# A change to a kernel

A Trainium2 kernel in Tile for eight cores. Each change is traced through the code before it is run; then its result is given, and at the end why.

## The inputs

From the reference program:

~~~python
D_MODEL = 2048
BATCH = 1
SEQ = 256
DEPTH = 1
MIX_WIDTH = D_MODEL
RWKV_HEAD_DIM = 64
RWKV_WIDTH = MIX_WIDTH // 2
RWKV_HEADS = RWKV_WIDTH // RWKV_HEAD_DIM
DECAY_LORA = 64
AAA_LORA = 64
GATE_LORA = 160
DIFF_HEAD_DIM = 64
DIFF_V_DIM = 2 * DIFF_HEAD_DIM
DIFF_WIDTH = MIX_WIDTH // 2
DIFF_HEADS = DIFF_WIDTH // DIFF_V_DIM
DIFF_QK_WIDTH = 2 * DIFF_HEADS * DIFF_HEAD_DIM
Q_BLOCK = 128
ROPE_THETA = 10000.0
D_FF = ((8 * D_MODEL // 3 + 255) // 256) * 256
N_BRANCHES = 2
NORM_EPS = 1e-6
RWKV_GN_EPS = 64e-5
SUBLN_EPS = 1e-5
RWKV_SEG_SIZES = (RWKV_WIDTH, RWKV_WIDTH, RWKV_WIDTH, DECAY_LORA, DECAY_LORA, AAA_LORA, AAA_LORA, GATE_LORA)
RWKV_COLS = sum(RWKV_SEG_SIZES)
DIFF_COLS = 2 * DIFF_QK_WIDTH + DIFF_WIDTH
GATE_COLS = N_BRANCHES * D_MODEL
IN_COLS = RWKV_COLS + DIFF_COLS + GATE_COLS
kernel_name = 'hybrid_rwkv7_diffattn_macaron_encoder'
~~~

The reference program's inputs, by name, type and shape, before any split over the cores:

~~~text
x: bfloat16 [1, 256, 2048]
ffn1_pre_g: bfloat16 [1, 2048]
ffn1_w_gu: bfloat16 [1, 2048, 11264]
ffn1_w_down: bfloat16 [1, 5632, 2048]
ffn1_post_g: bfloat16 [1, 2048]
mix_pre_g: bfloat16 [1, 2048]
w_in: bfloat16 [1, 2048, 10656]
mu_prev: bfloat16 [1, 3488]
mu_next: bfloat16 [1, 3488]
w0: bfloat16 [1, 2, 1024]
w_up: bfloat16 [1, 2, 64, 1024]
a0: bfloat16 [1, 2, 1024]
a_up: bfloat16 [1, 2, 64, 1024]
g_up: bfloat16 [1, 160, 1024]
k_k: bfloat16 [1, 1024]
k_a: bfloat16 [1, 1024]
r_k: bfloat16 [1, 16, 64]
gn_w: bfloat16 [1, 1024]
gn_b: bfloat16 [1, 1024]
lambda_q1: bfloat16 [1, 64]
lambda_k1: bfloat16 [1, 64]
lambda_q2: bfloat16 [1, 64]
lambda_k2: bfloat16 [1, 64]
subln_g: bfloat16 [1, 128]
w_branch_a: bfloat16 [1, 1024, 2048]
w_branch_b: bfloat16 [1, 1024, 2048]
w_out: bfloat16 [1, 2048, 2048]
mix_post_g: bfloat16 [1, 2048]
ffn2_pre_g: bfloat16 [1, 2048]
ffn2_w_gu: bfloat16 [1, 2048, 11264]
ffn2_w_down: bfloat16 [1, 5632, 2048]
ffn2_post_g: bfloat16 [1, 2048]
~~~

## The kernel

This version passes the check below. Parts that the changes do not touch are left out, as marked.

~~~python
import math
import numpy as np
import ml_dtypes
import concourse.bass as bass
import concourse.tile as tile
from concourse import mybir
from concourse.expressions import smin
BF = mybir.dt.bfloat16
F32 = mybir.dt.float32
A = mybir.AluOpType
AF = mybir.ActivationFunctionType
G8 = [list(range(8))]
DFF = 5632
FC = 704
RW = 3488
TH = math.exp(-0.5)
def input_shard_spec():
    c8 = ("core_a", "core_b", "hbm")
    return {
        "ffn1_w_down": (None, c8, None),
        "ffn2_w_down": (None, c8, None),
        "w_out": (None, c8, None),
# ... lines 23 to 34 left out
    }
def _bf(a):
    return np.ascontiguousarray(a.astype(ml_dtypes.bfloat16))
def _consts():
    p = np.arange(128)
    ident = np.eye(128)
    ones = np.full((128, 128), 1.0 / 2048)
    e16 = (p[:, None] % 16 == np.arange(16)[None, :]).astype(np.float64)
    early = _bf(np.concatenate([ident, ones, e16], 1))
    hblk = (p[:, None] // 64 == p[None, :] // 64).astype(np.float64)
    cen = np.eye(128) - hblk / 64
    perm = np.zeros((128, 128))
    for m in range(128):
        if m % 64 < 32:
            perm[m + 32, m] = -1
        else:
            perm[m - 32, m] = 1
    half = 32
    inv = (10000.0 ** (-np.arange(half, dtype=np.float32) / half)).astype(np.float32)
    ang = np.arange(256, dtype=np.float32)[None, :] * inv[p % 32][:, None]
    cos, sin = np.cos(ang), np.sin(ang)
    hs, s = p // 64, p % 64
    t64 = np.arange(64)
    smask = []
    for d in range(2):
        q = np.arange(128)
        ht, t = q // 64, q % 64
        same = hs[:, None] == ht[None, :]
        strict = (s[:, None] < t[None, :]) if d == 0 else (s[:, None] > t[None, :])
        incl = (s[:, None] <= t64[None, :]) if d == 0 else (s[:, None] >= t64[None, :])
        smask += [same & strict, incl, same & strict, incl]
    smask = np.concatenate([m.astype(np.float64) for m in smask], 1)
    lev = []
    for d in range(2):
        q = np.arange(128)
        ht, t = q // 64, q % 64
        same = hs[:, None] == ht[None, :]
        for l in range(6):
            b = 1 << l
            blk = (s[:, None] // (2 * b)) == (t[None, :] // (2 * b))
            so, to = (s[:, None] // b) % 2, (t[None, :] // b) % 2
            m = same & blk & ((so == 0) & (to == 1) if d == 0 else (so == 1) & (to == 0))
            lev.append(m.astype(np.float64))
    lev = np.concatenate(lev, 1)
    rst = np.ones((128, 1)) * (np.arange(260) % 65 != 0)[None, :]
    late = _bf(np.concatenate([hblk, cen, perm, cos, sin, smask, lev, rst], 1))
    return early, late
K = 1024
SPAN = {
    "early": (544, 0, 14), "rowsA": (256, 0, 0), "rowsP": (256, 0, 0), "gp": (64, 0, 0), "gv": (384, 0, 14), "onesf": (512, 0, 0),
    "xt0": (4 * K, 0, 0), "xt1": (4 * K, 0, 0), "xo": (4 * K, 0, 1), "xg": (8 * K, 0, 0), "junk": (4 * K, 0, 0),
    "R1": (K, 0, 1), "hres0": (K, 0, 14), "hres1": (K, 0, 14), "hm1": (3 * K, 0, 12), "lnr": (K, 0, 0),
    "wgu1": (44 * K, 0, 1), "wdn1": (20 * K, 0, 1),
    "wl": (2 * K, 0, 3), "wkk": (4 * K, 0, 3), "wr": (4 * K, 0, 3), "wv": (4 * K, 0, 3),
    "wq2": (4 * K, 0, 5), "wk2": (4 * K, 0, 5), "wv2": (4 * K, 0, 5), "wga": (8 * K, 0, 8), "wgb": (8 * K, 0, 8),
    "wba": (4 * K, 0, 8), "wbb": (4 * K, 0, 8), "wo": (8 * K, 0, 9),
    "rowsB": (256, 0, 3), "bv": (128, 0, 8), "wup": (512, 0, 4), "aup": (512, 0, 4),
    "gup": (K, 0, 8), "lamt": (512, 0, 3), "nlam": (32, 3, 8),
# ... lines 93 to 128 left out
    "scN": (2 * K, 5, 6),
    "mgr": (4 * K, 5, 6),
    "mg": (4 * K, 5, 7),
    "NL0": (2 * K, 5, 6),
    "sgg": (2 * K, 4, 8),
    "bs": (K, 4, 7),
    "wz": (K, 0, 14),
    "fa0": (4 * K, 13, 14), "fa1": (4 * K, 13, 14),
}
def _place(order):
    placed, off = [], {}
    for n in order:
        b, s, e = SPAN[n]
# ... lines 142 to 144 left out
        while moved:
            moved = False
            for po, pb, ps, pe in placed:
                if ps <= e and s <= pe and po < o + b and o < po + pb:
                    o = po + pb
                    moved = True
        placed.append((o, b, s, e))
        off[n] = o
    return off, max(p[0] + p[1] for p in placed)
def _pack():
    rng = np.random.default_rng(0)
    names = sorted(SPAN, key=lambda n: (-SPAN[n][0], SPAN[n][1]))
    best = _place(names)
    rank = {n: i for i, n in enumerate(names)}
    for _ in range(120):
        r2 = {n: rank[n] + rng.normal() * 8 for n in names}
        cand = _place(sorted(names, key=lambda n: r2[n]))
        if cand[1] < best[1]:
            best, rank = cand, r2
    return best
def kernel(tc, ins, outs):
    nc = tc.nc
    V, S, T, GP, SY = nc.vector, nc.scalar, nc.tensor, nc.gpsimd, nc.sync
    out = outs[0]
    early_np, late_np = _consts()
    early_d = nc.inline_tensor(early_np, name="c_early")
    late_d = nc.inline_tensor(late_np, name="c_late")
    pid = SY.partition_id()
    offs, _ = _pack()
    with tc.sbuf_pool(name="per", bufs=1) as per, tc.sbuf_pool(name="wk", bufs=2) as wk, tc.psum_pool(
        name="ps", bufs=8
    ) as pp:
        def bank(dtype=F32, ring="bk"):
            n = 512 if dtype == F32 else 1024
            return pp.tile([128, n], dtype, name=ring, tag=ring, bufs={"bk": 5, "fl": 2, "gt": 1}[ring])
        def behind(i_, dep, sync=False):
            if dep is not None:
                tc.add_manual_dep(
                    i_.ins,
                    dep.ins.name,
                    mybir.DependencyInfo(
                        mybir.DependencyClass.Sync if sync else mybir.DependencyClass.NoSync, mybir.DependencyReason.DATA
                    ),
                    reason="order",
                )
            return i_
        def tl(shape, dtype, name, at=None):
            return per.tile(shape, dtype, name=name, offset=offs[at or name])
        def wt(shape, dtype, tag, bufs=None):
            kw = {} if bufs is None else {"bufs": bufs}
            return wk.tile(shape, dtype, name=tag, tag=tag, **kw)
        S.preload_act_table_set("natural_log_exp_and_others")
        wz = per.tile([128, 512], BF, name="wz", offset=offs["wz"])
        V.memset(wz[:], 0.0)
        def warm(n, dep=None):
            pt = bank(ring="fl")
            i_ = dep
            for _ in range(n):
                i_ = behind(T.matmul(pt[:], wz[:, 0:128], wz[:], start=True, stop=True), i_)
            return i_
        warm(10)
        chain = []
        def wload(o, i, ahead=4):
            ins_ = SY.dma_start(out=o, in_=i)
            if len(chain) >= ahead:
                tc.add_manual_dep(
                    ins_.ins,
                    chain[-ahead].ins.name,
                    mybir.DependencyInfo(mybir.DependencyClass.Sync, mybir.DependencyReason.DATA),
                    reason="load pacing",
                )
            chain.append(ins_)
            return ins_
        x2 = ins["x"][0]
        xt = [tl([128, 2048], BF, f"xt{h}") for h in range(2)]
        for cc in range(2):
            for h in range(2):
                cs_ = slice(cc * 1024, (cc + 1) * 1024)
                SY.dma_start(out=xt[h][:, cs_], in_=x2[h * 128 : (h + 1) * 128, cs_])
        early = tl([128, 272], BF, "early")
        S.dma_start(out=early[:], in_=early_d[:])
        ident, ones, e16 = early[:, 0:128], early[:, 128:256], early[:, 256:272]
        rowsA = tl([96, 128], BF, "rowsA")
        rowsP = tl([16, 128], BF, "rowsP")
        S.dma_start(out=rowsP[:], in_=ins["ffn1_pre_g"][0].rearrange("(c p) -> c p", p=128))
        GP.memset(rowsA[0:16, :], 0.0)
        for i, n in enumerate(["", "ffn1_post_g", "mix_pre_g", "mix_post_g", "ffn2_pre_g", "ffn2_post_g"]):
            if i == 0:
                continue
            GP.dma_start(
                out=rowsA[i * 16 : (i + 1) * 16, :], in_=ins[n][0].rearrange("(c p) -> c p", p=128)
            )
        def load_gu(nm, tname, after=None):
            w = ins[nm][0]
            wt_ = tl([128, 16, 1408], BF, tname)
            for lo_, hi_ in ((0, 384), (384, 704)):
                up = min(hi_, 640)
                for k in range(0, 16, 4):
                    i_ = wload(
                        wt_[:, k : k + 4, lo_:hi_],
                        w[k * 128 : (k + 4) * 128, bass.ds(pid * FC + lo_, hi_ - lo_)].rearrange("(k p) c -> p k c", p=128),
                    )
                    if after is not None and k == 0:
                        hold(i_, after)
                    wload(
                        wt_[:, k : k + 4, 768 + lo_ : 768 + up],
                        w[k * 128 : (k + 4) * 128, bass.ds(pid * FC + DFF + lo_, up - lo_)].rearrange("(k p) c -> p k c", p=128),
                    )
            for k in range(0, 16, 8):
                wload(
                    wt_[:, k : k + 8, 704:768],
                    w[k * 128 : (k + 8) * 128, bass.ds(pid * FC + DFF + 640, 64)].rearrange("(k p) c -> p k c", p=128),
                )
            return wt_
        def load_gu2(afters):
            w = ins["ffn2_w_gu"][0]
            tiles = []
            for q in range(4):
                t = tl([128, 4, 1408], BF, f"wgu2{q}")
                for n_, (lo_, c0, cn) in enumerate(((0, 0, 704), (768, DFF, 640), (704, DFF + 640, 64))):
                    i_ = wload(
                        t[:, :, lo_ : lo_ + cn],
                        w[q * 512 : (q + 1) * 512, bass.ds(pid * FC + c0, cn)].rearrange("(k p) c -> p k c", p=128),
                        2,
                    )
                    if n_ == 0:
                        hold(i_, afters[q])
                tiles.append(t)
            return tiles
        wd5 = tl([128, 2048], BF, "wd5")
        GP.memset(wd5[64:128, :], 0.0)
        def load_dn(nm, tname, after=None):
            w = ins[nm][0]
            wd = tl([128, 5, 2048], BF, tname)
            for k in range(5):
                i_ = wload(wd[:, k, :], w[k * 128 : (k + 1) * 128, :])
                if after is not None and k == 0:
                    hold(i_, after)
            wload(wd5[0:64, :], w[640:704, :])
            return [wd[:, k, :] for k in range(5)] + [wd5[:]]
        def hold(i_, after):
            tc.add_manual_dep(
                i_.ins,
                after.ins.name,
                mybir.DependencyInfo(mybir.DependencyClass.Sync, mybir.DependencyReason.DATA),
                reason="load held back",
            )
        wgu1 = load_gu("ffn1_w_gu", "wgu1")
        xo = tl([32, 2048], BF, "xo")
        for h in range(2):
            wload(xo[h * 16 : (h + 1) * 16, :], x2[bass.ds(pid * 16 + h * 128, 16), :])
        wdn1 = load_dn("ffn1_w_down", "wdn1")
        win = ins["w_in"][0]
        def wcols(tag, start, n, after=None):
            w_ = tl([128, 16, n], BF, tag)
            for k in range(0, 16, 8):
                i_ = wload(
                    w_[:, k : k + 8, :],
                    win[k * 128 : (k + 8) * 128, bass.ds(start, n)].rearrange("(k p) c -> p k c", p=128),
                )
                if after is not None and k == 0:
                    hold(i_, after)
            return w_
        lstart = smin(pid * 64, pid * 32 + 128)
        wl = wcols("wl", lstart + 3072, 64)
        late = tl([128, late_np.shape[1]], BF, "late")
# ... lines 311 to 316 left out
        def lmask(d, l):
            o = 896 + 768 + (d * 6 + l) * 128
            return late[:, o : o + 128]
# ... lines 320 to 329 left out
        GP.dma_start(out=rowsB[6:8, :], in_=ins["w0"][0])
        GP.dma_start(out=rowsB[8:10, :], in_=ins["a0"][0])
        for i, n in enumerate(["k_k", "k_a"]):
            GP.dma_start(out=rowsB[10 + i : 11 + i, :], in_=ins[n][:, :])
        GP.dma_start(out=rowsB[12:13, :], in_=ins["r_k"].rearrange("o h n -> o (h n)"))
# ... lines 335 to 340 left out
        GP.dma_start(out=wup[:], in_=ins["w_up"][0].rearrange("d r c -> r d c"))
        GP.dma_start(out=aup[:], in_=ins["a_up"][0].rearrange("d r c -> r d c"))
        GP.dma_start(out=gup[0:32, 0:3, :], in_=ins["g_up"][0, 0:96, :].rearrange("(s r) c -> r s c", r=32))
        GP.dma_start(out=gup[:, 3, :], in_=ins["g_up"][0, 96:160, :])
# ... lines 345 to 347 left out
        onesf = tl([128, 128], F32, "onesf")
# ... lines 349 to 353 left out
        def gb(i, n):
            return gv[:, i * 16 : (i + 1) * 16].unsqueeze(2).to_broadcast([128, 16, n])
        xg = tl([128, 16, 256], BF, "xg")
        for b in range(4):
            pt = bank(BF)
            for j in range(4):
                c = b * 4 + j
                for h in range(2):
                    T.transpose(
                        pt[:, j * 256 + h * 128 : j * 256 + h * 128 + 128], xt[h][:, c * 128 : (c + 1) * 128], ident
                    )
            for j in range(4):
                c = b * 4 + j
                if b % 2 == 0:
                    V.tensor_scalar(xg[:, c, :], pt[:, j * 256 : (j + 1) * 256], gp[:, c : c + 1], None, A.mult)
                else:
                    S.activation(xg[:, c, :], pt[:, j * 256 : (j + 1) * 256], AF.Copy, scale=gp[:, c : c + 1])
        R1 = tl([128, 256], F32, "R1")
        pr1 = bank()
        junk = tl([128, 2048], BF, "junk")
        for h in range(2):
            ss = wt([128, 1], F32, "ss")
            S.activation(junk[:], xt[h][:], AF.Square, accum_out=ss[:])
            dg = wt([128, 128], F32, "dg")
            V.tensor_scalar(dg[:], ident, ss[:], None, A.mult)
            T.matmul(pr1[:, h * 128 : (h + 1) * 128], onesf[:], dg[:], start=True, stop=True)
        lnr = tl([128, 256], F32, "lnr")
        S.activation(lnr[:], pr1[:, 0:256], AF.Ln, bias=1e-6)
        S.activation(R1[:], lnr[:], AF.Exp, scale=-0.5)
        def glu_tile(hm, slot, n, gps, ups, R, rem=False):
            P = 64 if rem else 128
            e = wt([128, n], F32, "g_e")
            if R is not None:
                t = wt([128, n], F32, "g_t")
                V.tensor_tensor(t[0:P, :], gps, R[0:P, :], A.mult)
                src = t[0:P, :]
            else:
                src = gps
            S.activation(e[0:P, :], src, AF.Exp, scale=-1.0)
            S.activation(e[0:P, :], e[0:P, :], AF.Ln, bias=1.0)
            S.activation(e[0:P, :], e[0:P, :], AF.Exp, scale=-1.0)
            s_ = wt([128, n], F32, "g_s")
            V.tensor_tensor(s_[0:P, :], src, e[0:P, :], A.mult)
            if R is not None:
                GP.tensor_tensor(s_[0:P, :], s_[0:P, :], R[0:P, :], A.mult)
            V.tensor_tensor(hm[0:P, slot, :], ups, s_[0:P, :], A.mult)
        def evac(n, send, pb):
            if n % 2 == 0:
                S.copy(send[:, n * 512 : (n + 1) * 512], pb[:])
            else:
                V.tensor_copy(send[:, n * 512 : (n + 1) * 512], pb[:])
        def down_outer(hm, off, wd, send):
            pbs = [bank() for _ in range(4)]
            for n in range(4):
                for k in range(5):
                    T.matmul(
                        pbs[n][:], hm[:, k, off : off + 128], wd[k][:, n * 512 : (n + 1) * 512], start=(k == 0), stop=False
                    )
            for n in range(4):
                T.matmul(pbs[n][:], hm[:, 5, off : off + 128], wd[5][:, n * 512 : (n + 1) * 512], start=False, stop=True)
                evac(n, send, pbs[n])
            yield
        down_last = []
        def down(hm, off, wd, send, nk=6):
            for n in range(4):
                pb = bank()
                for k in range(nk):
                    i_ = T.matmul(
                        pb[:],
                        hm[:, k, off : off + 128],
                        wd[k][:, n * 512 : (n + 1) * 512],
                        start=(k == 0),
                        stop=(k == nk - 1),
                    )
                down_last.append(i_)
                evac(n, send, pb)
                yield
        def run(g, n=100):
            for _ in range(n):
                if next(g, "end") == "end":
                    return
        def a2a(dst, src, stream):
            with tc.collective(replica_groups=G8, shared_outs=[dst], sems=1, stream=stream) as cc:
                inc = cc.remote_dma_broadcast_einops(dst, src, remote_sem=cc.sems[0], rearrange="R (S p) f -> S (R p) f")
                cc.wait_inc(cc.sems[0], inc, acquire=[dst])
        def ag(dst, src, stream):
            with tc.collective(replica_groups=G8, shared_outs=[dst], sems=1, stream=stream) as cc:
                inc = cc.remote_dma_broadcast_einops(dst, src, remote_sem=cc.sems[0], repeat="R p f -> S p R f")
                cc.wait_inc(cc.sems[0], inc, acquire=[dst])
        def rstd_from(ps, n, lnscale, eps, add):
            l_ = wt([128, n], F32, f"ln{n}")
            S.activation(l_[:], ps, AF.Ln, bias=eps, scale=lnscale)
            r_ = wt([128, n], F32, f"rs{n}")
            S.activation(r_[:], l_[:], AF.Exp, scale=-0.5, bias=add)
            return r_
        def colsum16(sq, res):
            pb = bank()
            for c in range(16):
                i_ = T.matmul(pb[:, 0:16], ones, sq[:, c, :], start=(c == 0), stop=(c == 15))
            res.append(i_)
            return pb
        def boundary(h, recv, gpost, gpre, add, res):
            pb = bank()
            for c in range(16):
                i_ = T.matmul(pb[:, c * 16 : (c + 1) * 16], recv[:, c * 128 : (c + 1) * 128], e16, start=True, stop=True)
            res.append(i_)
            f = pb[:, 0:256].rearrange("p (c t) -> p c t", t=16)
            sq = wt([128, 16, 16], BF, "b_sq")
            S.activation(sq[:], f, AF.Square)
            t1 = wt([128, 16, 16], F32, "b_t1")
            V.tensor_tensor(t1[:], f, gb(gpost, 16), A.mult)
            yield
            pc = colsum16(sq, res)
            r_ = rstd_from(pc[:, 0:16], 16, 1.0, 1e-6, add)
            V.tensor_tensor(t1[:], t1[:], r_[:].unsqueeze(1).to_broadcast([128, 16, 16]), A.mult)
            if gpre is None:
                hj = wt([128, 2, 16, 8], BF, "hj")
                V.tensor_tensor(
                    hj[:].rearrange("p j t c -> p c j t"),
                    hres[h][:].rearrange("p (c j) t -> p c j t", j=2),
                    t1[:].rearrange("p (c j) t -> p c j t", j=2),
                    A.add,
                )
                res.append(hj)
                return
            V.tensor_tensor(hres[h][:], hres[h][:], t1[:], A.add)
            sq2 = wt([128, 16, 16], BF, "b_sq")
            S.activation(sq2[:], hres[h][:], AF.Square)
            t2 = wt([128, 16, 16], F32, "b_t2")
            V.tensor_tensor(t2[:], hres[h][:], gb(gpre, 16), A.mult)
            yield
            pc2 = colsum16(sq2, res)
            r2 = rstd_from(pc2[:, 0:16], 16, 1.0, 1e-6, 0.0)
            u = wt([128, 16, 16], BF, "b_u")
            V.tensor_tensor(u[:], t2[:], r2[:].unsqueeze(1).to_broadcast([128, 16, 16]), A.mult)
            res.append(u)
            yield
        LNH = math.log(0.5)
        uall = [None, None]
        def exchange(d0, d1, sends, gpost, gpre, add, sfx, w=0, follow=None, loads=None):
            run(d0)
            rv = [tl([128, 2048], BF, f"recv{sfx}{h}") for h in range(2)]
            a2a(rv[0][:], sends[0][:], "h0")
            res = [[], []]
            b0, b1 = (boundary(h, rv[h], gpost, gpre, add, res[h]) for h in range(2))
            def gather(h):
                ua = tl([128, 8, 256], BF, f"uall{sfx}{h}")
                ag(ua[:], res[h][3][:].rearrange("p c t -> p (c t)"), f"h{h}")
                uall[h] = ua
            if gpre is None:
                run(d1, 4)
                run(b0)
                store(0, res[0][-1])
                run(d1)
                a2a(rv[1][:], sends[1][:], "h1")
                run(b1)
                store(1, res[1][-1])
                return
            run(d1, 1)
            if loads is not None:
                loads[0](down_last[-1])
            run(d1)
            a2a(rv[1][:], sends[1][:], "h1")
            run(b0, 1)
            if loads is not None:
                loads[1](res[0][0])
            run(b0, 1)
            run(b1, 1)
            run(b0)
            gather(0)
            run(b1)
            gather(1)
            warm(w, res[0][2])
            if follow is not None:
                i_ = follow()
                if loads is not None:
                    loads[2](i_)
        def store(h, hj):
            pt = bank(BF)
            for j in range(2):
                T.transpose(pt[:, j * 128 : (j + 1) * 128], hj[:, j].rearrange("p t c -> p (t c)"), ident)
            fo = wt([128, 256], BF, "fo")
            V.tensor_copy(fo[:], pt[:, 0:256])
            fa = tl([128, 8, 256], BF, f"fa{h}")
            ag(fa[:], fo[:], f"h{h}")
            o_ = out[0, h * 128 : (h + 1) * 128, :].rearrange("(r t) (c f) -> (t c) r f", t=16, f=256)
            for k in range(2):
                (S if k and h else SY).dma_start(out=o_[k * 64 : (k + 1) * 64], in_=fa[k * 64 : (k + 1) * 64])
        def urhs(h, c):
            return uall[h][:].rearrange("p r (c t) -> p r c t", t=16)[:, :, c, :]
        hm1 = tl([128, 6, 256], BF, "hm1")
        GP.memset(hm1[64:128, 5, :], 0.0)
        pbs = [bank() for _ in range(3)]
        for c in range(16):
            for i in range(3):
                T.matmul(
                    pbs[i][:, 0:256], wgu1[:, c, i * 128 : (i + 1) * 128], xg[:, c, :], start=(c == 0), stop=(c == 15),
                    skip_group_check=True,
                )
                T.matmul(
                    pbs[i][:, 256:512], wgu1[:, c, 768 + i * 128 : 768 + (i + 1) * 128], xg[:, c, :], start=False,
                    stop=(c == 15), skip_group_check=True,
                )
        for i in range(3):
            glu_tile(hm1, i, 256, pbs[i][:, 0:256], pbs[i][:, 256:512], R1)
        for i in range(3, 5):
            pb = bank()
            for g in range(2):
                for c in range(16):
                    o = g * 768 + i * 128
                    T.matmul(
                        pb[:, g * 256 : (g + 1) * 256], wgu1[:, c, o : o + 128], xg[:, c, :], start=(c == 0), stop=(c == 15)
                    )
            glu_tile(hm1, i, 256, pb[:, 0:256], pb[:, 256:512], R1)
        pb = bank()
        for c in range(16):
            T.matmul(pb[:, 0:256], wgu1[:, c, 640:768], xg[:, c, :], start=(c == 0), stop=(c == 15))
        glu_tile(hm1, 5, 256, pb[0:64, 0:256], pb[64:128, 0:256], R1, rem=True)
        pva = bank(BF)
        T.transpose(pva[:, 0:96], rowsA[:], ident[0:96, 0:96])
        gv = tl([128, 96], F32, "gv")
        V.tensor_copy(gv[:], pva[:, 0:96])
        hres = [tl([128, 16, 16], F32, f"hres{h}") for h in range(2)]
        pxo = bank(BF)
        for c in range(16):
            T.transpose(pxo[:, c * 32 : (c + 1) * 32], xo[:, c * 128 : (c + 1) * 128], ident[0:32, 0:32])
        for h in range(2):
            V.tensor_copy(
                hres[h][:], pxo[:, 0:512].rearrange("p (c t) -> p c t", t=32)[:, :, h * 16 : (h + 1) * 16]
            )
        def half(w_, o, h, dep=None):
            for c in range(16):
                i_ = T.matmul(o[:, h * 128 : (h + 1) * 128], w_[:, c, :], urhs(h, c), start=(c == 0), stop=(c == 15))
                behind(i_, dep)
            return i_
        late_w = {}
        def load_v(dep):
            late_w["v"] = wcols("wv", pid * 128 + 2048, 128, dep)
        def load_q(dep):
            late_w["q"] = wcols("wq2", pid * 128 + RW, 128, dep)
        def load_rest(dep):
            hold(wload(late[:], late_d[:]), dep)
            late_w["k2"] = wcols("wk2", pid * 128 + RW + 1024, 128, dep)
        plo = bank()
        def proj0():
            return half(wl, plo[0:64, 0:256], 0)
        sends = [tl([128, 2048], BF, f"send{h}") for h in range(2)]
# ... lines 601 to 612 left out
        def col(i, P=128):
            return bv[0:P, i : i + 1]
# ... lines 615 to 621 left out
        V.scalar_tensor_tensor(nlam[:], le[:, 1:2], -0.2, le[:, 0:1], A.add, A.subtract)
        def proj(w_, o, dep=None):
            for h in range(2):
                half(w_, o, h, dep)
        def shift(ps, P, ci, pi, ni, name, dst):
            t = tl([P, 256], F32, name)
            S.activation(t[:], ps, AF.Copy, scale=col(ci, P))
            V.scalar_tensor_tensor(t[:, 1:256], ps[:, 0:255], col(pi, P), t[:, 1:256], A.mult, A.add)
            V.scalar_tensor_tensor(dst[:, 0:255], ps[:, 1:256], col(ni, P), t[:, 0:255], A.mult, A.add)
            GP.tensor_copy(dst[:, 255:256], t[:, 255:256])
        def flat(ap):
            return ap.rearrange("p n c -> p (n c)")
        def c4(ap):
            return ap.rearrange("p (c t) -> p c t", t=64)
        wv, wq2 = late_w["v"], late_w["q"]
        pk_, prr, pvv, pqk, pv2 = bank(), bank(), bank(), bank(ring="fl"), bank(ring="fl")
        first = ((wl, plo[0:64, 0:256]), (wkk, pk_[:, 0:256]), (wr, prr[:, 0:256]), (wv, pvv[:, 0:256]))
        for w_, o in first[1:]:
# ... lines 640 to 642 left out
        wk2 = late_w["k2"]
# ... lines 644 to 649 left out
        for w_, o in first[2:]:
# ... lines 651 to 668 left out
        def bdt(name, n):
            t = tl([128, n, 128], BF, name)
            GP.memset(t[0:64, :, 64:128], 0.0)
            GP.memset(t[64:128, :, 0:64], 0.0)
            return t
# ... lines 674 to 678 left out
        vT = tl([128, 4, 128], BF, "vT")
        def transposed(src, dst, n, dep=None):
            pt = bank(BF)
            for i in range(n):
                T.transpose(pt[:, i * 128 : (i + 1) * 128], src[:, i, :], ident)
            behind(S.copy(flat(dst[:]), pt[:, 0 : n * 128]), dep)
        def tables(name, dep):
            return behind(S.preload_act_table_set(name), dep)
        t_exp = tables("exp_and_others", kn_i)
# ... lines 688 to 690 left out
        wv2 = wcols("wv2", pid * 128 + RW + 2048, 128, lo_in)
        wga = wcols("wga", pid * 256 + RW + 3072, 256)
        wgb = wcols("wgb", pid * 256 + RW + 3072 + 2048, 256)
        wba = tl([128, 8, 256], BF, "wba")
        wbb = tl([128, 8, 256], BF, "wbb")
        wload(wbb[:], ins["w_branch_b"][0].rearrange("(k p) c -> p k c", p=128))
        wload(wba[:], ins["w_branch_a"][0].rearrange("(k p) c -> p k c", p=128))
        wo = tl([128, 2, 2048], BF, "wo")
        for k in range(2):
            wload(wo[:, k, :], ins["w_out"][0][k * 128 : (k + 1) * 128, :])
        hp = tc.high_priority()
        hp.__enter__()
# ... lines 703 to 706 left out
            T.matmul(pz[:, d * 256 : (d + 1) * 256], wup[:, d, :], thw[:, d * 256 : (d + 1) * 256], start=True, stop=True)
        for d in range(2):
            pa_i = T.matmul(pa[:, d * 256 : (d + 1) * 256], aup[:, d, :], lo[:, 2 + d, :], start=True, stop=True)
        hp.__exit__(None, None, None)
        rawq, rawk, v2 = tl([128, 256], BF, "rawq"), tl([128, 256], BF, "rawk"), tl([128, 256], BF, "v2")
        half(wq2, pqk[:, 0:256], 1)
        proj(wk2, pqk[:, 256:512], pa_i)
        S.copy(rawq[:], pqk[:, 0:256])
        S.copy(rawk[:], pqk[:, 256:512])
        proj(wv2, pv2[:, 0:256], pa_i)
        S.copy(v2[:], pv2[:, 0:256])
        hp = tc.high_priority()
        hp.__enter__()
        for d in range(2):
            behind(S.activation(sg[:, d, :], pz[:, d * 256 : (d + 1) * 256], AF.Tanh, scale=-0.5, bias=col(22 + d)), t_exp)
        for d in range(2):
            behind(S.activation(aa[:, d, :], pa[:, d * 256 : (d + 1) * 256], AF.Tanh, scale=-0.5, bias=col(24 + d)), t_exp)
        cb = tl([128, 8, 65], F32, "cb")
        sw = tl([128, 8, 65], F32, "sw")
        GP.memset(sw[:, :, 0:1], 0.0)
        for d in range(2):
            V.tensor_scalar(sw[:, d * 4 : d * 4 + 4, 1:65], c4(sg[:, d, :]), -1.0, 1.0, A.mult, A.add)
# ... lines 729 to 733 left out
        LN2 = math.log(2.0)
        S.activation(ea[:, 0:4], cx[:, 0:4], AF.Exp, scale=-TH / 2, bias=LN2)
        S.activation(eb[:, 0:4], cm[:, 0:4], AF.Exp, scale=TH / 2)
        S.activation(er[:, 0:4], cm[:, 0:4], AF.Exp, scale=-TH / 2)
# ... lines 738 to 742 left out
        def bd_mul(eng, dst, a, b):
            for hh in range(2):
                sl = slice(hh * 64, hh * 64 + 64)
                eng.tensor_tensor(dst[sl, :, hh * 64 : hh * 64 + 64], a[sl], b[sl], A.mult)
# ... lines 747 to 760 left out
        NL = [tl([128, 8, 128], BF, f"NL{l}") for l in range(0, 6)]
        Pm, Tm = tl([128, 8, 128], BF, "Pm0"), tl([128, 8, 128], BF, "Tm0")
        GS = [slice(0, 4), slice(4, 8)]
        def b4(ap):
            return ap.unsqueeze(1).to_broadcast([128, 4, 128])
# ... lines 766 to 786 left out
        RA = tl([128, 8, 128], BF, "RA")
        def mg_scores(q):
            pt = bank()
            for j in range(2):
                i, o = q * 2 + j, j * 256
                T.matmul(pt[:, o : o + 64], bez[:, i, :], rho[:, i, :], start=True, stop=True)
                T.matmul(pt[:, o + 64 : o + 192], kaz[:, i, :], alz[:, i, :], start=True, stop=True)
                T.matmul(pt[:, o + 192 : o + 256], kaz[:, i, :], rho[:, i, :], start=True, stop=True)
            S.copy(flat(raw[:, q * 2 : q * 2 + 2]), pt[:])
        def mg_mask(d):
            GP.tensor_tensor(
                mg_[:, GS[d]], raw[:, GS[d]], smask[d][:, 128:384].unsqueeze(1).to_broadcast([128, 4, 256]), A.mult
            )
        def mv(g):
            pt = bank()
            for j in range(4):
                i = g * 4 + j
                T.matmul(pt[:, j * 128 : (j + 1) * 128], mg_[:, i, 64:192], vT[:, i % 4, :], start=True, stop=True)
            S.copy(flat(RA[:, GS[g]]), pt[:])
# ... lines 806 to 875 left out
        def y_step(l, g, Tm):
            py = bank()
            for j in range(4):
                i = g * 4 + j
                T.matmul(py[:, j * 128 : (j + 1) * 128], NL[l][:, i, :], Tm[:, i, :], start=True, stop=True)
            Y = wt([128, 4, 128], BF, f"Y{g}", 1)
            S.copy(flat(Y[:]), py[:])
            return Y
# ... lines 884 to 924 left out
        pt = bank()
# ... lines 926 to 933 left out
        pt = bank()
# ... lines 935 to 969 left out
        for n_, (c, l_, r_) in enumerate(mm):
# ... lines 971 to 998 left out
        V.tensor_tensor(yt[:], pcn[:, 0:256], gg[:], A.mult)
        rg = rstd_from(psq[:, 0:256], 256, 1.0 / 64, 64e-5, 0.0)
        V.tensor_tensor(yt[:], yt[:], rg[:], A.mult)
        ya = tl([128, 256], BF, "ya")
        V.tensor_tensor(ya[:], yt[:], bon[:], A.add)
        hp.__exit__(None, None, None)
        gts = []
        for nm, w_ in (("a", wga), ("b", wgb)):
            pgt = bank(ring="gt")
            for n in range(2):
                proj(w_[:, :, n * 128 : (n + 1) * 128], pgt[:, n * 256 : (n + 1) * 256])
            e = tl([128, 512], F32, f"gt{nm}")
            S.activation(e[:], pgt[:], AF.Exp, scale=-1.0)
            S.activation(e[:], e[:], AF.Ln, bias=1.0)
            S.activation(e[:], e[:], AF.Exp, scale=-1.0)
            gts.append(e)
        yaall = tl([128, 8, 256], BF, "yaall")
        ag(yaall[:], ya[:], "h1")
        mg = []
        for w_, y_, g_ in ((wbb, yball, gts[1]), (wba, yaall, gts[0])):
            pm_ = bank()
            for n in range(2):
                for r in range(8):
                    branch_i = T.matmul(
                        pm_[:, n * 256 : (n + 1) * 256], w_[:, r, n * 128 : (n + 1) * 128], y_[:, r, :],
                        start=(r == 0), stop=(r == 7),
                    )
            V.tensor_tensor(g_[:], pm_[:], g_[:], A.mult)
            mg.append(g_)
        wdn2 = load_dn("ffn2_w_down", "wdn2", after=branch_i)
        mT = tl([128, 2, 256], BF, "mT")
        V.tensor_tensor(mT[:].rearrange("p n t -> p (n t)"), mg[0][:], mg[1][:], A.add)
        def ffn2(h, send):
            hm = hm1[:, :, h * 128 : (h + 1) * 128]
            for i in range(5):
                pb = bank(ring="fl")
                for g in range(2):
                    for c in range(16):
                        o = g * 768 + i * 128
                        T.matmul(
                            pb[:, g * 128 : (g + 1) * 128], wgu2[c // 4][:, c % 4, o : o + 128], urhs(h, c), start=(c == 0),
                            stop=(c == 15),
                        )
                glu_tile(hm, i, 128, pb[:, 0:128], pb[:, 128:256], None)
                yield
            pb = bank(ring="fl")
            for c in range(16):
                T.matmul(pb[:, 0:128], wgu2[c // 4][:, c % 4, 640:768], urhs(h, c), start=(c == 0), stop=(c == 15))
            glu_tile(hm, 5, 128, pb[0:64, 0:128], pb[64:128, 0:128], None, rem=True)
            yield from (down, down_outer)[h](hm, 0, wdn2, send)
        fsends = [tl([128, 2048], BF, f"sendf{h}") for h in range(2)]
        ff = [ffn2(h, fsends[h]) for h in range(2)]
        sends = [tl([128, 2048], BF, f"sendm{h}") for h in range(2)]
        exchange(
            *[down(mT, h * 128, [wo[:, k, :] for k in range(2)], sends[h], 2) for h in range(2)], sends, 3, 4, 0.0, "m", 7, lambda: run(ff[0], 1)
        )
        exchange(*ff, fsends, 5, None, LNH, "f")
~~~

## The check

Each version is built for the chip and then run in the instruction-level simulator with its race detector on. The run must end, and the outputs must be finite and agree with the reference within bounds. A version can fail by a data race, a semaphore race, a deadlock, NaN or inf, wrong values, a read of memory that it has not written, or a refusal by the build. The simulator fills memory that was never written with NaN and refuses most reads of bytes that still belong to an earlier tile. Tile gives a tile its slot at its first write; tiles of one tag take their slots in the order in which the code first writes them, while other ready work may be reordered; a deadlock over slots is found when the kernel is built.

## Change 1, to the kernel above

~~~diff
--- before.py
+++ after.py
@@ -78,7 +78,12 @@
     lev = np.concatenate(lev, 1)
     rst = np.ones((128, 1)) * (np.arange(260) % 65 != 0)[None, :]
     late = _bf(np.concatenate([hblk, cen, perm, cos, sin, smask, lev, rst], 1))
-    return early, late
+    m = np.arange(128)
+    pick = [(p[:, None] % 16 == m[None, :] // 8) & (m[None, :] % 8 == c) for c in range(8)]
+    same8 = (p[:, None] // 8 == m[None, :] // 8) / 2048.0
+    spread = (p[:, None] == m[None, :] % 8).astype(np.float64)
+    fin = _bf(np.concatenate([q.astype(np.float64) for q in pick] + [same8, spread], 1))
+    return early, late, fin
 K = 1024
 SPAN = {
     "early": (544, 0, 14), "rowsA": (256, 0, 0), "rowsP": (256, 0, 0), "gp": (64, 0, 0), "gv": (384, 0, 14), "onesf": (512, 0, 0),
@@ -132,6 +137,7 @@
     "NL0": (2 * K, 5, 6),
     "sgg": (2 * K, 4, 8),
     "bs": (K, 4, 7),
+    "fin": (2560, 10, 14), "g8": (512, 10, 14), "gfin": (512, 10, 14), "identf": (512, 10, 14), "blkf": (512, 10, 14), "hT0": (K, 10, 14), "hT1": (K, 10, 14),
     "wz": (K, 0, 14),
     "fa0": (4 * K, 13, 14), "fa1": (4 * K, 13, 14),
 }
@@ -166,9 +172,10 @@
     nc = tc.nc
     V, S, T, GP, SY = nc.vector, nc.scalar, nc.tensor, nc.gpsimd, nc.sync
     out = outs[0]
-    early_np, late_np = _consts()
+    early_np, late_np, fin_np = _consts()
     early_d = nc.inline_tensor(early_np, name="c_early")
     late_d = nc.inline_tensor(late_np, name="c_late")
+    fin_d = nc.inline_tensor(fin_np, name="c_fin")
     pid = SY.partition_id()
     offs, _ = _pack()
     with tc.sbuf_pool(name="per", bufs=1) as per, tc.sbuf_pool(name="wk", bufs=2) as wk, tc.psum_pool(
@@ -217,10 +224,11 @@
             return ins_
         x2 = ins["x"][0]
         xt = [tl([128, 2048], BF, f"xt{h}") for h in range(2)]
-        for cc in range(2):
+        def load_x(cc):
             for h in range(2):
                 cs_ = slice(cc * 1024, (cc + 1) * 1024)
                 SY.dma_start(out=xt[h][:, cs_], in_=x2[h * 128 : (h + 1) * 128, cs_])
+        load_x(0)
         early = tl([128, 272], BF, "early")
         S.dma_start(out=early[:], in_=early_d[:])
         ident, ones, e16 = early[:, 0:128], early[:, 128:256], early[:, 256:272]
@@ -240,6 +248,8 @@
             for lo_, hi_ in ((0, 384), (384, 704)):
                 up = min(hi_, 640)
                 for k in range(0, 16, 4):
+                    if lo_ == 0 and k == 4:
+                        load_x(1)
                     i_ = wload(
                         wt_[:, k : k + 4, lo_:hi_],
                         w[k * 128 : (k + 4) * 128, bass.ds(pid * FC + lo_, hi_ - lo_)].rearrange("(k p) c -> p k c", p=128),
@@ -273,15 +283,22 @@
             return tiles
         wd5 = tl([128, 2048], BF, "wd5")
         GP.memset(wd5[64:128, :], 0.0)
-        def load_dn(nm, tname, after=None):
+        def load_dn(nm, tname, after=None, upto=None):
             w = ins[nm][0]
             wd = tl([128, 5, 2048], BF, tname)
-            for k in range(5):
-                i_ = wload(wd[:, k, :], w[k * 128 : (k + 1) * 128, :])
-                if after is not None and k == 0:
-                    hold(i_, after)
-            wload(wd5[0:64, :], w[640:704, :])
+            def part(k0, k1, dep):
+                for k in range(k0, k1):
+                    i_ = wload(wd[:, k, :], w[k * 128 : (k + 1) * 128, :])
+                    if dep is not None and k == k0:
+                        hold(i_, dep)
+            if upto is None:
+                part(0, 5, after)
+                wload(wd5[0:64, :], w[640:704, :])
+            else:
+                part(0, upto, after)
+                rest[0] = lambda dep: (part(upto, 5, dep), wload(wd5[0:64, :], w[640:704, :]))
             return [wd[:, k, :] for k in range(5)] + [wd5[:]]
+        rest = [None]
         def hold(i_, after):
             tc.add_manual_dep(
                 i_.ins,
@@ -368,18 +385,6 @@
                     V.tensor_scalar(xg[:, c, :], pt[:, j * 256 : (j + 1) * 256], gp[:, c : c + 1], None, A.mult)
                 else:
                     S.activation(xg[:, c, :], pt[:, j * 256 : (j + 1) * 256], AF.Copy, scale=gp[:, c : c + 1])
-        R1 = tl([128, 256], F32, "R1")
-        pr1 = bank()
-        junk = tl([128, 2048], BF, "junk")
-        for h in range(2):
-            ss = wt([128, 1], F32, "ss")
-            S.activation(junk[:], xt[h][:], AF.Square, accum_out=ss[:])
-            dg = wt([128, 128], F32, "dg")
-            V.tensor_scalar(dg[:], ident, ss[:], None, A.mult)
-            T.matmul(pr1[:, h * 128 : (h + 1) * 128], onesf[:], dg[:], start=True, stop=True)
-        lnr = tl([128, 256], F32, "lnr")
-        S.activation(lnr[:], pr1[:, 0:256], AF.Ln, bias=1e-6)
-        S.activation(R1[:], lnr[:], AF.Exp, scale=-0.5)
         def glu_tile(hm, slot, n, gps, ups, R, rem=False):
             P = 64 if rem else 128
             e = wt([128, n], F32, "g_e")
@@ -402,15 +407,16 @@
                 S.copy(send[:, n * 512 : (n + 1) * 512], pb[:])
             else:
                 V.tensor_copy(send[:, n * 512 : (n + 1) * 512], pb[:])
-        def down_outer(hm, off, wd, send):
+        def down_outer(hm, off, wd, send, nk=6):
             pbs = [bank() for _ in range(4)]
             for n in range(4):
-                for k in range(5):
+                for k in range(nk - 1):
                     T.matmul(
                         pbs[n][:], hm[:, k, off : off + 128], wd[k][:, n * 512 : (n + 1) * 512], start=(k == 0), stop=False
                     )
+            k = nk - 1
             for n in range(4):
-                T.matmul(pbs[n][:], hm[:, 5, off : off + 128], wd[5][:, n * 512 : (n + 1) * 512], start=False, stop=True)
+                T.matmul(pbs[n][:], hm[:, k, off : off + 128], wd[k][:, n * 512 : (n + 1) * 512], start=False, stop=True)
                 evac(n, send, pbs[n])
             yield
         down_last = []
@@ -466,16 +472,6 @@
             pc = colsum16(sq, res)
             r_ = rstd_from(pc[:, 0:16], 16, 1.0, 1e-6, add)
             V.tensor_tensor(t1[:], t1[:], r_[:].unsqueeze(1).to_broadcast([128, 16, 16]), A.mult)
-            if gpre is None:
-                hj = wt([128, 2, 16, 8], BF, "hj")
-                V.tensor_tensor(
-                    hj[:].rearrange("p j t c -> p c j t"),
-                    hres[h][:].rearrange("p (c j) t -> p c j t", j=2),
-                    t1[:].rearrange("p (c j) t -> p c j t", j=2),
-                    A.add,
-                )
-                res.append(hj)
-                return
             V.tensor_tensor(hres[h][:], hres[h][:], t1[:], A.add)
             sq2 = wt([128, 16, 16], BF, "b_sq")
             S.activation(sq2[:], hres[h][:], AF.Square)
@@ -502,21 +498,21 @@
                 uall[h] = ua
             if gpre is None:
                 run(d1, 4)
-                run(b0)
-                store(0, res[0][-1])
+                last_residual(0, rv[0])
                 run(d1)
                 a2a(rv[1][:], sends[1][:], "h1")
-                run(b1)
-                store(1, res[1][-1])
+                last_residual(1, rv[1])
                 return
             run(d1, 1)
             if loads is not None:
-                loads[0](down_last[-1])
+                if loads[0] is not None:
+                    loads[0](down_last[-1])
             run(d1)
             a2a(rv[1][:], sends[1][:], "h1")
             run(b0, 1)
             if loads is not None:
-                loads[1](res[0][0])
+                if loads[1] is not None:
+                    loads[1](res[0][0])
             run(b0, 1)
             run(b1, 1)
             run(b0)
@@ -528,12 +524,21 @@
                 i_ = follow()
                 if loads is not None:
                     loads[2](i_)
-        def store(h, hj):
-            pt = bank(BF)
-            for j in range(2):
-                T.transpose(pt[:, j * 128 : (j + 1) * 128], hj[:, j].rearrange("p t c -> p (t c)"), ident)
+        def last_residual(h, recv):
+            pb = bank()
+            for c in range(8):
+                T.matmul(
+                    pb[:, 0:256], fin[:, c * 128 : (c + 1) * 128], recv[:, c * 256 : (c + 1) * 256], start=(c == 0), stop=(c == 7)
+                )
+            sq, ss = wt([128, 256], BF, "b_sq"), wt([128, 1], F32, "ss")
+            S.activation(sq[:], pb[:, 0:256], AF.Square, accum_out=ss[:])
+            t1 = wt([128, 256], F32, "b_t1")
+            V.tensor_tensor(t1[:], pb[:, 0:256], gfin[:], A.mult)
+            pc = bank()
+            T.matmul(pc[:, 0:1], blkf[:], ss[:], start=True, stop=True)
+            r_ = rstd_from(pc[:, 0:1], 1, 1.0, 1e-6, LNH)
             fo = wt([128, 256], BF, "fo")
-            V.tensor_copy(fo[:], pt[:, 0:256])
+            V.scalar_tensor_tensor(fo[:], t1[:], r_[:], hT[h][:], A.mult, A.add)
             fa = tl([128, 8, 256], BF, f"fa{h}")
             ag(fa[:], fo[:], f"h{h}")
             o_ = out[0, h * 128 : (h + 1) * 128, :].rearrange("(r t) (c f) -> (t c) r f", t=16, f=256)
@@ -554,6 +559,19 @@
                     pbs[i][:, 256:512], wgu1[:, c, 768 + i * 128 : 768 + (i + 1) * 128], xg[:, c, :], start=False,
                     stop=(c == 15), skip_group_check=True,
                 )
+            if c == 11:
+                R1 = tl([128, 256], F32, "R1")
+                pr1 = bank()
+                junk = tl([128, 2048], BF, "junk")
+                for h in range(2):
+                    ss = wt([128, 1], F32, "ss")
+                    S.activation(junk[:], xt[h][:], AF.Square, accum_out=ss[:])
+                    dg = wt([128, 128], F32, "dg")
+                    V.tensor_scalar(dg[:], ident, ss[:], None, A.mult)
+                    T.matmul(pr1[:, h * 128 : (h + 1) * 128], onesf[:], dg[:], start=True, stop=True)
+                lnr = tl([128, 256], F32, "lnr")
+                S.activation(lnr[:], pr1[:, 0:256], AF.Ln, bias=1e-6)
+                S.activation(R1[:], lnr[:], AF.Exp, scale=-0.5)
         for i in range(3):
             glu_tile(hm1, i, 256, pbs[i][:, 0:256], pbs[i][:, 256:512], R1)
         for i in range(3, 5):
@@ -710,10 +728,10 @@
         hp.__exit__(None, None, None)
         rawq, rawk, v2 = tl([128, 256], BF, "rawq"), tl([128, 256], BF, "rawk"), tl([128, 256], BF, "v2")
         half(wq2, pqk[:, 0:256], 1)
-        proj(wk2, pqk[:, 256:512], pa_i)
+        proj(wk2, pqk[:, 256:512])
         S.copy(rawq[:], pqk[:, 0:256])
         S.copy(rawk[:], pqk[:, 256:512])
-        proj(wv2, pv2[:, 0:256], pa_i)
+        proj(wv2, pv2[:, 0:256])
         S.copy(v2[:], pv2[:, 0:256])
         hp = tc.high_priority()
         hp.__enter__()
@@ -1014,20 +1032,20 @@
             gts.append(e)
         yaall = tl([128, 8, 256], BF, "yaall")
         ag(yaall[:], ya[:], "h1")
-        mg = []
+        mT = tl([128, 2, 256], BF, "mT")
         for w_, y_, g_ in ((wbb, yball, gts[1]), (wba, yaall, gts[0])):
-            pm_ = bank()
             for n in range(2):
+                pm_ = bank()
                 for r in range(8):
                     branch_i = T.matmul(
-                        pm_[:, n * 256 : (n + 1) * 256], w_[:, r, n * 128 : (n + 1) * 128], y_[:, r, :],
-                        start=(r == 0), stop=(r == 7),
+                        pm_[:, 0:256], w_[:, r, n * 128 : (n + 1) * 128], y_[:, r, :], start=(r == 0), stop=(r == 7)
                     )
-            V.tensor_tensor(g_[:], pm_[:], g_[:], A.mult)
-            mg.append(g_)
-        wdn2 = load_dn("ffn2_w_down", "wdn2", after=branch_i)
-        mT = tl([128, 2, 256], BF, "mT")
-        V.tensor_tensor(mT[:].rearrange("p n t -> p (n t)"), mg[0][:], mg[1][:], A.add)
+                gn_ = g_[:, n * 256 : (n + 1) * 256]
+                V.tensor_tensor(gn_, pm_[:, 0:256], gn_, A.mult)
+                if w_ is wba:
+                    V.tensor_tensor(mT[:, n, :], gts[1][:, n * 256 : (n + 1) * 256], gn_, A.add)
+            if w_ is wbb:
+                wdn2 = load_dn("ffn2_w_down", "wdn2", branch_i, 2)
         def ffn2(h, send):
             hm = hm1[:, :, h * 128 : (h + 1) * 128]
             for i in range(5):
@@ -1035,11 +1053,12 @@
                 for g in range(2):
                     for c in range(16):
                         o = g * 768 + i * 128
-                        T.matmul(
+                        i_ = T.matmul(
                             pb[:, g * 128 : (g + 1) * 128], wgu2[c // 4][:, c % 4, o : o + 128], urhs(h, c), start=(c == 0),
                             stop=(c == 15),
                         )
                 glu_tile(hm, i, 128, pb[:, 0:128], pb[:, 128:256], None)
+                gu_last.append(i_)
                 yield
             pb = bank(ring="fl")
             for c in range(16):
@@ -1047,9 +1066,37 @@
             glu_tile(hm, 5, 128, pb[0:64, 0:128], pb[64:128, 0:128], None, rem=True)
             yield from (down, down_outer)[h](hm, 0, wdn2, send)
         fsends = [tl([128, 2048], BF, f"sendf{h}") for h in range(2)]
+        gu_last = []
+        fin, g8 = tl([128, 1280], BF, "fin"), tl([8, 256], BF, "g8")
+        gfin = tl([128, 256], BF, "gfin")
+        identf, blkf = tl([128, 128], F32, "identf"), tl([128, 128], F32, "blkf")
+        def load_fin(dep):
+            rest[0](dep)
+            wload(fin[:], fin_d[:])
+            wload(g8[:], ins["ffn2_post_g"][0].rearrange("(c f) -> c f", f=256))
+            pt = bank()
+            T.matmul(pt[:, 0:256], fin[0:8, 1152:1280], g8[:], start=True, stop=True)
+            V.tensor_copy(gfin[:], pt[:, 0:256])
+            GP.tensor_copy(identf[:], ident)
+            GP.tensor_copy(blkf[:], fin[:, 1024:1152])
+            for h in range(2):
+                hj = wt([128, 2, 16, 8], F32, "hj")
+                GP.tensor_copy(
+                    hj[:].rearrange("p j t c -> p c j t"), hres[h][:].rearrange("p (c j) t -> p c j t", j=2)
+                )
+                pt = bank()
+                for j in range(2):
+                    T.matmul(
+                        pt[:, j * 128 : (j + 1) * 128], hj[:, j].rearrange("p t c -> p (t c)"), identf[:], start=True, stop=True
+                    )
+                V.tensor_copy(hT[h][:], pt[:, 0:256])
+        hT = [tl([128, 256], F32, f"hT{h}") for h in range(2)]
+        def ff0():
+            run(ff[0], 1)
+            return gu_last[-1]
         ff = [ffn2(h, fsends[h]) for h in range(2)]
         sends = [tl([128, 2048], BF, f"sendm{h}") for h in range(2)]
         exchange(
-            *[down(mT, h * 128, [wo[:, k, :] for k in range(2)], sends[h], 2) for h in range(2)], sends, 3, 4, 0.0, "m", 7, lambda: run(ff[0], 1)
+            *[(down_outer, down)[h](mT, h * 128, [wo[:, k, :] for k in range(2)], sends[h], 2) for h in range(2)], sends, 3, 4, 0.0, "m", 7, ff0, (None, None, load_fin)
         )
         exchange(*ff, fsends, 5, None, LNH, "f")
~~~

### Trace

1. Hunks in order.
 - `_consts` returns `fin`: 8 pick blocks, `same8`, `spread`, 128 columns each.
 - `SPAN` gains `fin`, `g8`, `gfin`, `identf`, `blkf`, `hT0`, `hT1`, phases 10 to 14.
 - The second x half is loaded inside `load_gu`.
 - `load_dn` gains `upto` and `rest[0]`.
 - The R1 block moves to c == 11 of the first gate/up loop.
 - `down_outer` gains `nk`.
 - `boundary` loses its final branch; `store` becomes `last_residual`.
 - `loads` entries may be None.
 - `proj(wk2)` and `proj(wv2)` lose `pa_i`.
 - The branch loop uses one bank per n, and `wdn2` starts loading after the wbb pass.
 - `ffn2` records `gu_last`; `load_fin` and `ff0` are added, and the "m" exchange takes `down_outer` for h=0.

2. Do the constants have the right shape and size? 10 blocks × 128 = 1280 columns × 2 bytes = 2560, the `fin` entry. `g8` and `gfin` are 256 bf16 = 512 bytes; `identf` and `blkf` are 128 fp32 = 512; `hT` is 256 fp32 = 1024. All match. The new spans sum to 6656 bytes in late phases; `hj` grows by 512 bytes × 2. The total cannot be formed, since part of `SPAN` and of `_place` is left out.

3. Is x complete before use? `load_x(0)` writes columns 0 to 1023 of both xt tiles, and `load_x(1)` writes 1024 to 2047 at lo_ == 0, k == 4. `load_gu` is called once in the printed lines, for ffn1, so it runs once. Transposes for c = 8 to 15 and the `Square` follow in program order, and Tile orders them behind those DMAs. The two wloads ahead on SY wait on nothing, since pacing starts at four. Closed.

4. Does the R1 move break the banks? Ring "bk" has 5 slots. The four transpose tiles come before pbs 0 to 2 at c=0, then `pr1` at c=11: with three live accumulators `pr1` is a fourth bank, its slot freed by the xg copies. `pr1` matmuls carry `start=True` in their own bank, and the Trainium skill's PSUM page limits that clear to the bank written, so the open pbs groups keep their bits. `dg` needs `ss`, which needs only xt; no PE result feeds back. `R1` is written before the first `glu_tile`. Closed.

5. Does removing `pa_i` harm the shared bank `pqk`? `half(wq2, pqk[:, 0:256], 1)` and then `proj(wk2, pqk[:, 256:512])` use one bank, and every group has `start=True`. If wk2's h=0 group ran interleaved with wq2's h=1 group, one clear would drop the other's partial sum. Both write the same PSUM tile from TensorE, and for such a pair Tile keeps queue order within the bank, so wk2's groups stay behind wq2's in program order. `pv2` is a separate tile. The removed edge was NoSync towards `pa_i`, in another bank. Nothing that feeds `pa_i` needs wk2 or wv2 results in the printed lines. This closes on bank order rather than on an explicit edge.

6. Are the branch sums right? For wbb, n=0 and 1 write pm_ columns 0:256 and multiply `gts[1]` slices in place. For wba the slice of `gts[0]` is multiplied, then `mT[:, n, :]` = gts[1] slice + gn_. The same values result as before. Four banks pass through the ring, each released by its multiply.

7. Is the split of wdn2 sound? `load_dn(..., branch_i, 2)` loads k = 0, 1, the k = 0 load held behind the last wbb matmul. `rest[0]` loads k = 2, 3, 4 and wd5 rows 0 to 63 in `load_fin`. `load_fin` runs inside exchange "m", after only one yield of ff[0]; the down matmuls come in the next exchange, so every row is written first. wd5 rows 64 to 127 keep the zeros. The new point is that wdn2's first write now precedes the reads of wba, yaall and `gts[0]`. Could its bytes alias theirs? Its `SPAN` line is left out; with a start at 8 the placement excludes wba (0 to 8), with a later start it could share. The passing code already wrote wdn2 before reading the `gts` in the mT add, so a start no later than the gates' end fits it, but this is not proved.

8. Does the "m" exchange run? `down_outer` with nk=2: four banks of five, k=0 with `start=True`, then k=1 with `stop=True`, and `wd` has exactly two entries. h=1 uses `down`. `loads` = (None, None, load_fin) passes both None tests. `ff0` advances ff[0] to its first yield, after `gu_last.append(i_)`, so `gu_last[-1]` exists. The held DMA waits for a PE instruction earlier in program order whose inputs are earlier loads and the gather; no cycle.

9. Is `load_fin` correct? gfin: `fin[0:8, 1152:1280]` has p == m % 8, K = 8, against g8 [8, 256], so row m holds gain chunk m % 8. hres has been updated by both boundaries before `follow`. hj[p, j, t, c] = hres[p, 2c+j, t]; the matmul against `identf` puts it at row t*8+c, column j*128+p, which is channel c*256 + j*128 + p. hj and identf are both fp32, and GP copies touch only SBUF. The two j groups finish one after the other in disjoint columns. `hT` is bound before the call. The seven new tiles first get data here, after the printed uses of wo, whose phase ends at 9.

10. Does `last_residual` agree? recv rows are source*16 + t. pick_c sends p % 16 == t to m = t*8 + c, so row m receives the sum over eight sources of columns c*256 to c*256+255. First c=0 starts, middle c=4 adds zeros to other rows, c=7 stops. `ss` sums 256 squares in fp32; blkf sums the eight rows of one token, times 1/2048, exact in bf16. Then exp(-0.5 ln(mean + eps) + LNH) is half the reciprocal root, and fo = t1*r_ + hT. Layout t*8+c matches the output rearrange `(t c) r f`. VectorE reads at most one PSUM operand in each instruction.

11. Could rings deadlock at the end? In order: pb, pc of h=0, then four banks of `down_outer`, then pb, pc of h=1. The first pair needs only the h0 exchange, sent before. Tags `b_sq`, `b_t1`, `ss` have two slots and their last uses come promptly. The unused generators b0 and b1 write nothing.

12. Weighing: no fault follows from the printed lines. The riskiest new access is the early wdn2 write, ordered by its hold and the span placement, whose entry is unseen; next is the shared `pqk` bank, closed by TensorE queue order within the tile. The forecast is that the version passes, with residual doubt over wdn2's address and the repacked space.

Verdict before the run: it passes the check (chance of passing: 77 in 100).

### Result

The version passed the check.

## Why change 1 passed

A near version read memory that it had not written, or went out of bounds:

~~~text
concourse.bass_interp.WorkerFailure: Worker process crashed during simulation: 1 (exit code 1), 2 (exit code 1), 3 (exit code 1), 4 (exit code 1), 5 (exit code 1), 6 (exit code 1), 7 (exit code 1), 8 (exit code 1)
Worker 1 raised ValueError: gfin_1952: access pattern [[2048, 16], [1, 2048]] at element offset 0, with 2-byte elements, spans bytes [0, 4096) of each partition, counted from the tensor's first byte there, but the tensor's bytes there are [0, 512). On trn2 a run past the end does not wrap into the next partition: it lands on whatever is allocated after the tensor in the same one. Keep the access inside the tensor, or allocate one tensor that covers the whole range
[cut]
~~~

From that version to this one:

~~~diff
--- before.py
+++ after.py
@@ -82,5 +82,6 @@
     pick = [(p[:, None] % 16 == m[None, :] // 8) & (m[None, :] % 8 == c) for c in range(8)]
     same8 = (p[:, None] // 8 == m[None, :] // 8) / 2048.0
-    fin = _bf(np.concatenate([q.astype(np.float64) for q in pick] + [same8], 1))
+    spread = (p[:, None] == m[None, :] % 8).astype(np.float64)
+    fin = _bf(np.concatenate([q.astype(np.float64) for q in pick] + [same8, spread], 1))
     return early, late, fin
 K = 1024
@@ -137,5 +138,5 @@
     "sgg": (2 * K, 4, 8),
     "bs": (K, 4, 7),
-    "fin": (2304, 10, 14), "gfin": (512, 10, 14), "identf": (512, 10, 14), "blkf": (512, 10, 14), "hT0": (K, 10, 14), "hT1": (K, 10, 14),
+    "fin": (2560, 10, 14), "g8": (512, 10, 14), "gfin": (512, 10, 14), "identf": (512, 10, 14), "blkf": (512, 10, 14), "hT0": (K, 10, 14), "hT1": (K, 10, 14),
     "wz": (K, 0, 14),
     "fa0": (4 * K, 13, 14), "fa1": (4 * K, 13, 14),
@@ -1067,5 +1068,5 @@
         fsends = [tl([128, 2048], BF, f"sendf{h}") for h in range(2)]
         gu_last = []
-        fin = tl([128, 1152], BF, "fin")
+        fin, g8 = tl([128, 1280], BF, "fin"), tl([8, 256], BF, "g8")
         gfin = tl([128, 256], BF, "gfin")
         identf, blkf = tl([128, 128], F32, "identf"), tl([128, 128], F32, "blkf")
@@ -1073,8 +1074,8 @@
             rest[0](dep)
             wload(fin[:], fin_d[:])
-            wload(
-                gfin[:].rearrange("(t c) f -> t c f", c=8),
-                ins["ffn2_post_g"][0].rearrange("(c f) -> c f", f=256).unsqueeze(0).to_broadcast([16, 8, 256]),
-            )
+            wload(g8[:], ins["ffn2_post_g"][0].rearrange("(c f) -> c f", f=256))
+            pt = bank()
+            T.matmul(pt[:, 0:256], fin[0:8, 1152:1280], g8[:], start=True, stop=True)
+            V.tensor_copy(gfin[:], pt[:, 0:256])
             GP.tensor_copy(identf[:], ident)
             GP.tensor_copy(blkf[:], fin[:, 1024:1152])
~~~

The easiest place to break was getting the eight gain chunks onto 128 partitions of `gfin`. Row m = t*8 + c needs chunk c = m % 8.

The near version tried this with one DMA into `gfin[:].rearrange("(t c) f -> t c f", c=8)`. Its message gives the pattern [[2048, 16], [1, 2048]]: 16 partition steps of 8 × 256 elements, each followed by a run of 2048 elements. That is 4096 bytes in a tensor holding 512 bytes per partition. The deciding rule is in the message and in the Trainium skill's SBUF and DMA pages: partitions come from dim 0 alone, and a later run stays inside the partition.

The passing version loads `g8` as [8, 256], one 512-byte row in each of 8 partitions. The replication is then done by `T.matmul(pt[:, 0:256], fin[0:8, 1152:1280], g8[:], start=True, stop=True)`. `spread` holds 1 where p == m % 8, so with K = 8 each output row selects exactly one chunk, and `V.tensor_copy(gfin[:], pt[:, 0:256])` fills all 256 columns. `fin` grew to 10 × 128 = 1280 columns, 2560 bytes, matching its `SPAN` entry. Every access stays inside its tensor.

On a chip. No chip run of this version is shown, and a pass in the simulator leaves that open.

The trace in hindsight. The forecast was right. Step 9 decided it, by tracing `spread` and `g8` to `gfin` row m = chunk m % 8; step 2 fixed the sizes.





Steps 2 and 7 rested on left-out lines: `_place` and the `SPAN` entry of `wdn2`. The pass settles, for the simulator, both the space and the early write of `wdn2`, and the bank order that step 5 leaned on.

To carry over. When a DMA replicates rows across SBUF partitions, check that only dim 0 of the SBUF-side pattern steps partitions and that each later run fits the tensor's bytes in one partition.
